# A change to a kernel

A Trainium2 kernel in raw Bass. Each change is traced through the code before it is run; then its result is given, and at the end why.

## The inputs

From the reference program:

~~~python
D_MODEL = 1024
BATCH = 1
SEQ = 256
DEPTH = 2
N_A_LAYERS = DEPTH // 2
N_B_LAYERS = DEPTH - N_A_LAYERS
SSM_EXPAND = 2
D_INNER = SSM_EXPAND * D_MODEL
SSM_HEAD_DIM = 64
SSM_HEADS = D_INNER // SSM_HEAD_DIM
SSM_GROUPS = 4
SSM_STATE = 128
CONV_WIDTH = 4
CHUNK = 256
CONV_DIM = D_INNER + 2 * SSM_GROUPS * SSM_STATE
SSM_IN_DIM = D_INNER + CONV_DIM + SSM_HEADS
MLA_HEADS = 16
QK_NOPE = 64
QK_ROPE = 32
V_HEAD = 64
Q_LORA = 384
KV_LORA = 256
ROPE_BASE = 10000.0
Q_BLOCK = 128
MLA_IN_DIM = Q_LORA + MLA_HEADS * V_HEAD
EPS = 1e-6
MIX_WIDTH = D_MODEL
ATT_WIDTH = MIX_WIDTH // 2
FOURIER_WIDTH = MIX_WIDTH - ATT_WIDTH
N_HEADS = 8
HEAD_DIM = ATT_WIDTH // (2 * N_HEADS)
V_HEAD_DIM = 2 * HEAD_DIM
N_FGROUPS = 4
FGROUP_DIM = FOURIER_WIDTH // N_FGROUPS
IN_COLS = 3 * ATT_WIDTH + FOURIER_WIDTH
D_FF = ((8 * D_MODEL + 3 * 256 - 1) // (3 * 256)) * 256
LN_EPS = 1e-5
SUBLN_EPS = 1e-5
ALPHA = (2.0 * DEPTH) ** 0.25
BETA = (8.0 * DEPTH) ** -0.25
LAMBDA_STD = 0.1
def setup_inputs(seed=0):
    out = dict(first_inputs(seed))
    for name, value in second_inputs(seed + 1).items():
        if name != "x":
            out[name + "_2"] = value
    return out
def setup_inputs(seed=0):
    import zlib
    import numpy as np
    out = dict(_drawn_inputs(seed))
    spreads = {}
    factors = {'g_pre': 4.7,
     'ssm_conv_b': 4.995,
     'ssm_g_out': 7.182,
     'kv_g_in': 8.0,
     'kv_g_latent': 8.0,
     'mla_g_q': 8.0,
     'g_final': 5.251,
     'ln_in_g_2': 5.166,
     'ln_in_b_2': 3.84,
     'lam_params_2': 2.725,
     'subln_g_2': 40.258,
     'b_f_2': 35.855,
     'ln1_g_2': 3.946,
     'ln1_b_2': 3.719,
     'ln2_g_2': 3.865,
     'ln2_b_2': 10.217}
    for name, (base, spread) in spreads.items():
        noise = np.random.default_rng([zlib.crc32(name.encode()), seed]).standard_normal(out[name].shape)
        drawn = base * np.exp(spread * noise) if base else spread * noise
        out[name] = __import__('jax').numpy.asarray(drawn.astype(out[name].dtype))
    for name, factor in factors.items():
        out[name] = (out[name] * factor).astype(out[name].dtype)
    return out
~~~

## The kernel

This version passes the check below. Parts that the changes do not touch are left out, as marked.

~~~python
import math
from contextlib import ExitStack
import numpy as np
import concourse.bass as bass
from concourse import mybir
F32 = mybir.dt.float32
F32R = mybir.dt.float32r
I32 = mybir.dt.int32
ACT = mybir.ActivationFunctionType
ALU = mybir.AluOpType
AX = mybir.AxisListType.X
P = 128
S = 256
T = S // P
D = 1024
KT = D // P
DEPTH = 2
D_INNER, SSM_HEADS, SSM_GROUPS, SSM_STATE, SSM_HD = 2048, 32, 4, 128, 64
CONV_DIM, CONV_W = D_INNER + 2 * SSM_GROUPS * SSM_STATE, 4
HPG = SSM_HEADS // SSM_GROUPS
GW = D_INNER // SSM_GROUPS
# ... lines 22 to 38 left out
FF_UNITS = D_FF // S
# ... lines 40 to 50 left out
def unit_plan():
    plan = [("bc", i) for i in range(4)] + [("xs", i) for i in range(8)]
# ... lines 53 to 56 left out
    for l in range(DEPTH):
# ... lines 58 to 60 left out
        for j in range(FF_UNITS + 2):
            if j < FF_UNITS:
                plan += [("gu", l, j, 0), ("gu", l, j, 1)]
            if j >= 2:
                plan += [("down", l, j - 2)]
    return plan
Z_SPLITS = {3: 2, 6: 3, 9: 4, 13: 5}
Z_LOWS = {4: 2, 8: 3, 11: 4, 15: 5}
# ... lines 69 to 85 stand in the diff
    GAINED["cq", _i] = ("g_pre1", 4 * _i, 4, Q_LORA)
for _i in range(4):
    GAINED["gate", _i] = ("g_pre1", 4 * (_i % 2), 4, 512)
UNITS = unit_plan()
NU = len(UNITS)
UNIT = {name: n for n, name in enumerate(UNITS)}
# ... lines 92 to 98 left out
def fourier_count(kind, g):
    return F_ORDER.index((kind, g)) + 1
def copied_count(g):
    return sum(1 for k_, _ in F_ORDER[:fourier_count("pq", g)] if k_ == "pq")
def fill_plan():
    plan = [(("x", j), "v") for j in range(4)]
    plan += [(("xs", i), "a") for i in range(8)]
    plan += [(("y", g, j), "v") for g in range(SSM_GROUPS) for j in range(2)]
# ... lines 107 to 126 left out
FILL = {name: n for n, (name, _) in enumerate(FILLS)}
# ... lines 128 to 146 left out
def build(nc, x, wstream, tables, vecs, rows, pos, wsmall, wf, params, out):
    with ExitStack() as ctx:
# ... lines 149 to 165 left out
        par = sb("par", [P, 2, 2, D])
# ... lines 167 to 172 left out
        arena = sb("arena", [P, 13312])
        ps = ctx.enter_context(nc.psum_tensor("ps", [P, 8, 512], F32))
        G = [ps[:, i, :] for i in range(4)]
        X = [ps[:, 4 + i, :] for i in range(2)]
        TP = [ps[:, 6 + i, :] for i in range(2)]
        def bank_of(f):
            return (TP + X)[f] if f < 4 else TP[f % 2]
# ... lines 180 to 202 left out
        ncl, ex, earg = sp[2], sp[3], sp[4][:, 0:32]
# ... lines 204 to 213 left out
        mv = scal(4)
        half_scale = scal(T)
        zb = arena[:, 0:4096].rearrange("p (t c) -> p t c", t=T)
        xsb = arena[:, 4096:8192].rearrange("p (t c) -> p t c", t=T)
        cbm = arena[:, 8192:9728].rearrange("p (g c) -> p g c", g=SSM_GROUPS)
# ... lines 219 to 225 stand in the diff
        idr = sb("idr", [P, 32], F32R)
        wsm = arena[:, 4096:4608].rearrange("p (k c) -> p k c", k=KT)
        xn = arena[:, 0:2048].rearrange("p (t c) -> p t c", t=T)
        junk = arena[:, 8192:10240].rearrange("p (t c) -> p t c", t=T)
        xsf = arena[:, 1024:2048].rearrange("p (r k c) -> p r k c", r=2, k=2)
        conv = arena[:, 3072:4096].rearrange("p (r c) -> p r c", r=4)
        qb = arena[:, 0:3072].rearrange("p (t c) -> p t c", t=T)
        kb = arena[:, 3072:6144].rearrange("p (t c) -> p t c", t=T)
        vb = arena[:, 6144:8192].rearrange("p (t c) -> p t c", t=T)
        gb = arena[:, 8192:10240].rearrange("p (t c) -> p t c", t=T)
        xn1 = arena[:, 6144:8192].rearrange("p (t c) -> p t c", t=T)
        cn = arena[:, 10240:10752].rearrange("p (t c) -> p t c", t=T)
        qn = arena[:, 10752:11520].rearrange("p (t c) -> p t c", t=T)
        qkr = arena[:, 10240:11264].rearrange("p (r c) -> p r c", r=2)
        smr = arena[:, 11264:12032].rearrange("p (r c) -> p r c", r=2)
        ptr = arena[:, 12032:12800].rearrange("p (r c) -> p r c", r=2)
        rtmp = arena[:, 12800:13312]
        qkt = arena[:, 0:2048].rearrange("p (k c) -> p k c", k=8)
        v2 = arena[:, 2048:3072].rearrange("p (t c) -> p t c", t=T)
        u2 = arena[:, 3072:4096].rearrange("p (t c) -> p t c", t=T)
        cw = arena[:, 4096:5120].rearrange("p (q k) -> p q k", q=2)
        pqr = arena[:, 11776:12800].rearrange("p (r q k) -> p r q k", r=2, q=2)
        dpr = arena[:, 5120:7168].rearrange("p (r c t k) -> p r c t k", r=2, c=2, t=T)
        dar = arena[:, 7168:8192].rearrange("p (r t k) -> p r t k", r=2, t=T)
        dpt = arena[:, 8192:9216].rearrange("p (r k) -> p r k", r=2)
        dsr = arena[:, 9216:10240].rearrange("p (r t k) -> p r t k", r=2, t=T)
        od = arena[:, 10240:11264].rearrange("p (t c) -> p t c", t=T)
        osq = arena[:, 11264:11776]
        wfs = arena[:, 12800:13312]
        sgr = arena[:, 0:1024].rearrange("p (r t c) -> p r t c", r=2, t=T)
        hfr = arena[:, 1024:2048].rearrange("p (r t c) -> p r t c", r=2, t=T)
        xsum = arena[:, 2048:4096].rearrange("p (t c) -> p t c", t=T)
# ... lines 258 to 263 left out
        first_rest, w_hi, w_lo_v, w_lo_p, w_used = sem("first_rest"), sem("w_hi"), sem("w_lo_v"), sem("w_lo_p"), sem("w_used")
# ... lines 265 to 268 left out
        dve_step, act_step, pool_step = sem("dve_step"), sem("act_step"), sem("pool_step")
# ... lines 270 to 279 left out
        cb_psum, cb_done = sem("cb_psum"), sem("cb_done")
        clh_hi, clh_done, ex_done, bc_psum, bounded, e_done, m_done = (
            sem("clh_hi"), sem("clh_done"), sem("ex_done"), sem("bc_psum"), sem("bounded"), sem("e_done"), sem("m_done"))
        xdt_done, xe_done, int_psum, int_read = (
            sem("xdt_done"), sem("xe_done"), sem("int_psum"), sem("int_read"))
        y_head, dx_done, y_raw, z_copied, z_silu = (
            sem("y_head"), sem("dx_done"), sem("y_raw"), sem("z_copied"), sem("z_silu"))
# ... lines 287 to 305 left out
        ln_mv, ln_rs, ln_done = sem("ln_mv"), sem("ln_rs"), sem("ln_done")
# ... lines 307 to 313 left out
            def until(self, name, ahead=AHEAD):
                while self.n < min(UNIT[name] + 1 + ahead, NU):
                    self.one(self.n)
                    self.n += 1
# ... lines 318 to 350 left out
        def _(pe):
# ... lines 352 to 363 left out
            def tile_products(name, t, ah, al, kts, nks, width, banks, first, last):
# ... lines 365 to 369 left out
                for i, k in enumerate(kts):
# ... lines 371 to 428 left out
            def keep_busy(bank, n):
                for _ in range(n):
                    pe.matmul(bank, ones[:, :], ones[:, :].unsqueeze(1).to_broadcast([P, 4, P]),
# ... lines 432 to 458 left out
            def group_products(g):
                if g < 2:
                    pe.wait_ge((cum_done, clh_done)[g], 1)
                else:
                    pe.wait_ge(cb_done, g - 1)
# ... lines 464 to 470 left out
            for i in range(12):
                if i >= 4:
                    pe.wait_ge(conv_done, 2 * (i - 3))
                name = ("bc", i) if i < 4 else ("xs", i - 4)
# ... lines 475 to 503 left out
            def z_piece(q, k):
                c, i, t = q // 4, q // 2 % 2, q % 2
                if k == 0 and i == 0:
                    if c == 0:
                        pe.wait_ge(conv_done, 2 * (9 + t))
                    elif c < 3:
                        pe.wait_ge(z_copied, T * (c - 1) + t + 1)
                    else:
                        pe.wait_ge(y_raw, T * 2 + t + 1)
                bank = G[t] if c < 3 else G[2 + t]
                s = unit_ready(("z", 2 * c + i))
                wh = whi[:, s, :].rearrange("p (k c) -> p k c", k=4)
                wl = wlo[:, s, :].rearrange("p (k c) -> p k c", k=4)
                h_ = ahi[:, 4 * i + k, t * P:(t + 1) * P]
                l_ = alo[:, 4 * i + k, t * P:(t + 1) * P]
                pe.matmul(bank, h_, wh[:, k, :], start=(i == 0 and k == 0), stop=False,
                          skip_group_check=True)
                pe.matmul(bank, h_, wl[:, k, :], start=False, stop=False, skip_group_check=True)
                mm = pe.matmul(bank, l_, wh[:, k, :], start=False, stop=(i == 1 and k == 3),
                               skip_group_check=True)
                if t == 1 and k == 3:
                    mm.then_inc(w_used, 1)
# ... lines 526 to 544 stand in the diff
                    mm = pe.matmul(bank[:, j * S:(j + 1) * S],
# ... lines 546 to 563 stand in the diff
                m = mring[:, h % MR, :]
                o = slice(h % HPG * SSM_HD, (h % HPG + 1) * SSM_HD)
                xc = slice(h * SSM_HD, (h + 1) * SSM_HD)
                b0, b1 = YB[g % 2]
# ... lines 568 to 571 left out
            def y_turn(g):
                pe.wait_ge(y_raw, T * SSM_GROUPS)
# ... lines 574 to 585 left out
            for p in range(PAIRS):
                if p % 4 == INTER_AT:
                    inter(p // 4)
                if p + 2 < PAIRS:
# ... lines 590 to 599 left out
            pe.wait_ge(m_done, PAIRS)
            pe.wait_ge(int_read, SSM_GROUPS)
            y_turn(1)
            def half_products(name, t, b, ah, al, kts, bank, first, last):
                s_ = first_half_ready(name)
                c = slice(b * 512, (b + 1) * 512)
                for i, k in enumerate(kts):
# ... lines 607 to 616 left out
            def acc_tail(stage, names, n0, ah_of, between):
# ... lines 618 to 620 left out
                for t, b, n in order:
# ... lines 622 to 624 left out
                    if (t, b, n) in between:
                        between[t, b, n]()
# ... lines 627 to 632 left out
            def acc_units(stage, names, ah_of, first_wait, skew, between):
# ... lines 634 to 636 left out
                for n, (name, kts, ready) in enumerate(names[:whole]):
# ... lines 638 to 640 left out
                acc_tail(stage, names, whole, ah_of, between)
# ... lines 642 to 657 left out
            def banks_free():
                pe.wait_ge(y_raw, T * SSM_GROUPS)
# ... lines 660 to 862 left out
            for l in range(DEPTH):
# ... lines 864 to 968 left out
                for h in range(NH + 1):
# ... lines 970 to 975 left out
                    for kind, g in fourier_steps(h):
                        fourier(kind, g)
# ... lines 978 to 989 left out
                for kind, g in fourier_steps(NH + 1):
                    fourier(kind, g)
                w_o_half(2, 0, 0)
                for kind, g in fourier_steps(NH + 2):
                    fourier(kind, g)
# ... lines 995 to 1011 left out
                lead_units([("gu", l, j, i) for j in range(2) for i in range(2)], ("hm", l),
                           [[X[0], X[1]], [G[0], G[1]]], 2 + 2 * l)
                def gate_up(j):
                    for i in range(2):
                        if i == 0:
                            pe.wait_ge(gu_done, T * (FF_UNITS * l + max(j, 3) - (j == 2) * 2))
                        streamed(("gu", l, j, i), ahi, alo, range(4 * i, 4 * i + 4), 4, 512,
# ... lines 1019 to 1040 left out
                between = {(0, 1, FF_UNITS - 3): lambda: ff_turn(FF_UNITS - 1)}
                if l + 1 < DEPTH:
                    between[1, 1, FF_UNITS - 3] = lambda: turn_tile_when(("h", l + 1), 0)
                acc_tail(3 + 2 * l, [None] * (FF_UNITS - 3) + tail, FF_UNITS - 3, lambda n: (bhi, blo), between)
        @block.scalar
        def _(act):
            step = [0]
            def link(ins):
                step[0] += 1
                ins.then_inc(act_step, 1)
                act.wait_ge(act_step, step[0])
# ... lines 1052 to 1066 left out
            def load_par(k):
# ... lines 1068 to 1073 left out
                act.dma_start(par[:, k % 2, 0:n, :], params[r, :].partition_broadcast(P)
# ... lines 1075 to 1079 left out
            def squares(n, src, width, wait=None, between=None, scale=None):
# ... lines 1081 to 1083 left out
                for t in range(T):
# ... lines 1085 to 1089 left out
                    if between:
                        between(t)
# ... lines 1092 to 1103 left out
            def tile_hi(name, t):
                for b in range(2):
                    f = FILL[(*name, t, b)]
                    act.wait_ge(tp_full, f + 1)
                    act.copy(ahi[:, 4 * b:4 * b + 4, t * P:(t + 1) * P],
                             TP[f % 2].rearrange("p (k c) -> p k c", k=4)).then_inc(tp_hi, 1)
# ... lines 1110 to 1112 left out
            split.until(("bc", 0), 0)
# ... lines 1114 to 1131 left out
            def last_taps(i):
                made(act, ("bc", i) if i < 4 else ("xs", i - 4))
# ... lines 1134 to 1150 left out
            def xs_out(i):
                f = FILL["xs", i]
                act.wait_ge(tp_full, f + 1)
                act.copy(xsb[:, :, i * S:(i + 1) * S], TP[f % 2].rearrange("p (t c) -> p t c", t=T)
                         ).then_inc(tp_a, 1)
            for i in range(12):
                split.until(("bc", i) if i < 4 else ("xs", i - 4))
# ... lines 1158 to 1174 left out
            xs_out(5)
            def z_copy(c):
                made(act, ("z", 2 * c + 1))
                for t in range(T):
# ... lines 1179 to 1185 stand in the diff
                        e_ = bank[:, j * S + t * P:j * S + (t + 1) * P]
                        ins = act.activation(e_, e_, ACT.Exp, bias=ncl[:, t * 32 + h:t * 32 + h + 1])
                ins.then_inc(e_done, 1)
            act.wait_ge(cb_psum, SSM_GROUPS)
            act.activation(ex[:, 0:32], earg, ACT.Exp)
            act.activation(ex[:, 32:64], clx[:, 1, 0, :], ACT.Exp).then_inc(ex_done, 1)
# ... lines 1192 to 1197 left out
            for p in range(2, PAIRS):
# ... lines 1199 to 1236 left out
            act.wait_ge(y_raw, T * SSM_GROUPS)
# ... lines 1238 to 1283 left out
            def mla_qk(h):
# ... lines 1285 to 1288 left out
                act.copy(qkr[0:QKD, h % 2, :], TP[f % 2][0:QKD, :]).then_inc(tp_a, 1)
# ... lines 1290 to 1340 left out
            for l in range(DEPTH):
# ... lines 1342 to 1380 left out
                def fourier_out(kind, g):
                    act.wait_ge(f_full, 2 * NG * l + fourier_count(kind, g))
                    if kind == "pq":
# ... lines 1384 to 1390 left out
                def diff_pt_out(h):
# ... lines 1392 to 1395 left out
                    act.copy(dpt[:, h % 2, :], TP[f % 2]).then_inc(tp_a, 1)
# ... lines 1397 to 1419 left out
                for h in (NH + 1, NH + 2):
                    for kind, g in fourier_steps(h):
                        fourier_out(kind, g)
                split.until(("gu", l, 0, 0), 0)
                for j in range(2):
                    halves_hi(("do", l, j), bhi, 2 * j, ("subln", 2 * l))
                split.until(("gu", l, 0, 1), 0)
                tile_hi(("hm", l), 0)
                split.until(("gu", l, 1, 1), 0)
# ... lines 1429 to 1434 left out
                for j in range(FF_UNITS):
                    stage_split(("gu", l, j, 1))
                    made(act, ("gu", l, j, 1))
# ... lines 1438 to 1442 left out
                    stage_split(("gu", l, j + 1, 1) if j + 1 < FF_UNITS else ("down", l, j - 1))
# ... lines 1444 to 1449 left out
        def _(dve):
            step = [0]
            def link(ins):
                step[0] += 1
                ins.then_inc(dve_step, 1)
                dve.wait_ge(dve_step, step[0])
            def split_one(u):
                dve.wait_ge(w_hi, u + 1)
                if UNITS[u] in GAINED:
                    gain, g0, n, w = GAINED[UNITS[u]]
                    for k in range(n):
                        c = slice(k * w, (k + 1) * w)
                        ins = dve.scalar_tensor_tensor(wlo[:, u % SPL, c], raw[:, u % RAW, c],
                                                       vcol(gain, g0 + k), whi[:, u % SPL, c].bitcast(F32),
                                                       ALU.mult, ALU.subtract)
# ... lines 1465 to 1469 left out
                dve.tensor_tensor(wlo[:, u % SPL, c], raw[:, u % RAW, c],
                                  whi[:, u % SPL, c].bitcast(F32), ALU.subtract).then_inc(w_lo_v, 1)
                if u >= UNIT[WHOLE_FROM]:
# ... lines 1473 to 1475 left out
                    dve.tensor_tensor(wlo[:, u % SPL, c], raw[:, u % RAW, c],
                                      whi[:, u % SPL, c].bitcast(F32), ALU.subtract).then_inc(w_lo_p, 1)
            split = Splitter(dve, split_one)
            def halves_lo(name, hi, lo, k0, gain=None, n=2, also=None):
# ... lines 1480 to 1482 left out
                if gain is None:
                    ins = dve.tensor_tensor(lo[:, k0:k0 + n, :],
                                            bank[:, 0:n * S].rearrange("p (k c) -> p k c", k=n),
                                            hi[:, k0:k0 + n, :].bitcast(F32), ALU.subtract)
                else:
                    for h_, l_, k_, g_, i_ in [(hi, lo, k0, *gain)] + (also or []):
                        for k in range(n):
                            ins = dve.scalar_tensor_tensor(
                                l_[:, k_ + k, :], bank[:, k * S:(k + 1) * S], vcol(g_, i_ + k),
                                h_[:, k_ + k, :].bitcast(F32), ALU.mult, ALU.subtract)
# ... lines 1493 to 1503 left out
            split.until(("bc", 0), 0)
# ... lines 1505 to 1507 left out
            def trig_first():
# ... lines 1509 to 1516 left out
                link(dve.tensor_scalar(turns, ang, 1.0 / (2 * math.pi), magic, ALU.mult, ALU.add))
                link(dve.tensor_scalar(turns, turns, magic, None, ALU.subtract))
# ... lines 1519 to 1521 left out
                link(dve.scalar_tensor_tensor(red, turns, -c1, ang, ALU.mult, ALU.add))
                link(dve.scalar_tensor_tensor(red, turns, -c2, red, ALU.mult, ALU.add))
                link(dve.scalar_tensor_tensor(red, turns, -c3, red, ALU.mult, ALU.add))
                dve.tensor_scalar(red, red, math.pi, -math.pi, ALU.min, ALU.max).then_inc(trig_pre, 1)
            def lam_first():
                lp = rowv("lam").rearrange("p (l f k) -> p l f k", l=DEPTH, f=4)
                for l in range(DEPTH):
                    for c in range(2):
                        link(dve.tensor_tensor(osq[:, 0:HD], lp[:, l, 2 * c, :], lp[:, l, 2 * c + 1, :],
                                               ALU.mult))
                        link(dve.tensor_reduce(lamv[:, 2 * l + c:2 * l + c + 1], osq[:, 0:HD], AX, ALU.add))
                dve.tensor_copy(lamv[:, 12:13], lamv[:, 0:1]).then_inc(lam_pre, 1)
            def trig_second():
                dve.wait_ge(trig_sin, 1)
                link(dve.tensor_tensor(trig[:, 4, :, :], trig[:, 3, :, :], trig[:, 3, :, :], ALU.mult))
                dve.tensor_scalar(trig[:, 4, :, :], trig[:, 4, :, :], -2.0, 1.0, ALU.mult, ALU.add
                                  ).then_inc(trig_done, 1)
                dve.wait_ge(lam_exp, 1)
                for l in range(DEPTH):
                    link(dve.tensor_scalar(lamv[:, 8 + l:9 + l], lamv[:, 5 + 2 * l:6 + 2 * l],
                                           lamv[:, 4 + 2 * l:5 + 2 * l], -lambda_init(l),
                                           ALU.subtract, ALU.add))
                    dve.tensor_scalar(vcol("subln", 2 * l, 2), vcol("subln", 2 * l, 2), 1.0 - lambda_init(l),
                                      None, ALU.mult)
            def dt_first():
                dve.wait_ge(row_in, 16)
                dve.wait_ge(dt_psum, 1)
                for t in range(T):
                    ins = dve.tensor_tensor(sp[2][:, t * 32:(t + 1) * 32], X[1][:, t * 32:(t + 1) * 32],
                                            rowv("dt_bias"), ALU.add)
# ... lines 1552 to 1555 left out
            def dt_ratio():
                dve.wait_ge(dt_exp, 1)
                link(dve.tensor_scalar(s1, e, 2.0, None, ALU.add))
# ... lines 1559 to 1562 left out
            def dt_series():
                for k in (15, 13, 11, 9):
                    link(dve.scalar_tensor_tensor(ac, ac, 1.0 / k, s2, ALU.add, ALU.mult))
            def dt_second():
                for k in (7, 5, 3):
                    link(dve.scalar_tensor_tensor(ac, ac, 1.0 / k, s2, ALU.add, ALU.mult))
                link(dve.scalar_tensor_tensor(ac, ac, 1.0, s1, ALU.add, ALU.mult))
                link(dve.scalar_tensor_tensor(dt, ac, 2.0, dt, ALU.mult, ALU.add))
# ... lines 1571 to 1576 left out
            def convolve(i):
                dve.wait_ge(tap_done, 2 * i + 2)
                for k in (2, 1, 0):
                    for n in (2 * i, 2 * i + 1):
# ... lines 1581 to 1585 left out
                        dve.scalar_tensor_tensor(acc, src, vcol("conv_w", CONV_W * ct + k), acc,
                                                 ALU.mult, ALU.add
                                                 ).then_inc(conv_step if k else conv_done, 1)
            def decay_inputs():
# ... lines 1590 to 1594 left out
                dve.tensor_tensor(earg, X[0][:, 64:96], clx[:, 0, 0, :], ALU.subtract)
                dve.tensor_copy(idr[0:32, :], ident[0:32, 0:32])
                dve.tensor_copy(idr[64:P, :], ident[64:P, 0:32])
                dve.tensor_copy(clh[64:P, :], ident[64:P, 0:1].to_broadcast([64, S]))
                dve.tensor_copy(idr[32:64, :], ident[32:64, 32:64]).then_inc(cum_done, 1)
            def decay_lows():
                dve.wait_ge(clh_hi, 1)
                dve.tensor_tensor(clh[32:64, :], X[1][32:64, 0:S], clh[32:64, :].bitcast(F32), ALU.subtract
                                  ).then_inc(clh_done, 1)
            def group_masks(g):
                dve.wait_ge(cb_psum, g + 1)
                dve.tensor_tensor(cbm[:, g, :], X[g % 2][:, 0:384], const("mask3"), ALU.mult
                                  ).then_inc(cb_done, 1)
            for i in range(12):
                split.until(("bc", i) if i < 4 else ("xs", i - 4))
# ... lines 1610 to 1619 left out
                    decay_inputs()
                if i == CUM_AT + 1:
                    decay_lows()
                if i in (CB_AT, CB_AT + 1):
# ... lines 1624 to 1630 stand in the diff
                dve.tensor_tensor(pair_bank(p), pair_bank(p), own.to_broadcast([P, 2, T, P]), ALU.min
                                  ).then_inc(bounded, 1)
            def mixw(p):
                dve.wait_ge(e_done, p + 1)
                if p >= MR // 2:
                    dve.wait_ge(y_head, 2 * p + 2 - MR)
                r = 2 * p % MR
                m = mring[:, r:r + 2, :].rearrange("p j (t c) -> p j t c", t=T)
# ... lines 1639 to 1658 stand in the diff
            bound(0)
            bound(1)
            mixw(0)
            mixw(1)
            split.until(("z", 1))
            bound(2)
            for p in range(PAIRS):
                if p >= 2:
                    mixw(p)
                if 3 <= p + 1 < PAIRS:
                    bound(p + 1)
                if p % 4 == INTER_AT + 1:
# ... lines 1671 to 1675 left out
            y_out(SSM_GROUPS - 1)
            def gate_y(g):
                c = slice(g * GW, (g + 1) * GW)
                for t in range(T):
                    dve.wait_ge(z_silu, T * g + t + 1)
                    dve.wait_ge(y_raw, T * g + t + 1)
# ... lines 1682 to 1713 left out
            def add_half(n, t, b, name, scale, dst):
# ... lines 1715 to 1719 left out
                dve.scalar_tensor_tensor(dst[:, t, c], res[:, t, c], scale, acc_bank(n, t, b), ALU.mult, ALU.add
                                         ).then_inc(acc_read, 1)
            def tile_lo(name, t):
                for b in range(2):
# ... lines 1724 to 1726 left out
                    dve.tensor_tensor(alo[a], TP[f % 2].rearrange("p (k c) -> p k c", k=4),
                                      ahi[a].bitcast(F32), ALU.subtract).then_inc(tp_v, 1)
# ... lines 1729 to 1766 left out
            def rotate(xa, xb_, t, heads):
                cos = trig[:, 4, t, :].unsqueeze(1).to_broadcast([P, heads, HR])
                sin = trig[:, 5, t, :].unsqueeze(1).to_broadcast([P, heads, HR])
# ... lines 1770 to 1774 left out
                dve.tensor_tensor(xa, xa, a, ALU.subtract)
                return dve.tensor_tensor(xb_, xb_, b, ALU.add)
# ... lines 1777 to 1780 left out
            for t in range(T):
                kd = kb[:, t, :].rearrange("p (h w) -> p h w", w=QKD)
                kr = krope[:, t * ROPE:(t + 1) * ROPE].rearrange("p (h w) -> p h w", h=1)
                dve.tensor_copy(kd[:, :, NOPE:QKD], kr.to_broadcast([P, MH, ROPE])).then_inc(k_rope, 1)
# ... lines 1785 to 1799 left out
            def mla_max(h):
# ... lines 1801 to 1804 left out
                for c, m in ((slice(0, S), 1), (slice(S, S + P), 0)):
                    ins = dve.tensor_tensor_reduce(r[:, c], X[h % 2][:, c], const("causal")[:, c],
                                                   -scale, BIG, ALU.add, ALU.min, nm[:, m:m + 1])
                ins.then_inc(s_max, 1)
            def mla_pt_out(h):
# ... lines 1810 to 1813 left out
                dve.tensor_copy(ptr[:, h % 2, :], TP[f % 2][:, 0:384]).then_inc(tp_v, 1)
# ... lines 1815 to 1819 left out
            def gate_second(t):
                dve.wait_ge(gate_tanh, t + 1)
                c = gb[:, t, 512:1024]
                dve.scalar_tensor_tensor(c, c, 1.0, G[2 + t], ALU.add, ALU.mult).then_inc(gate_done, 1)
# ... lines 1824 to 1827 left out
            def gate_o(q, t):
# ... lines 1829 to 1832 left out
                r_ = prc[:, MH * t + 4 * q:MH * t + 4 * q + 4].unsqueeze(2).to_broadcast([P, 4, VH])
# ... lines 1834 to 1861 left out
            def half_stats(t, b):
                st = bst.rearrange("p (t b s) -> p t b s", t=T, b=2)
                return dve.bn_stats(st[:, t, b, :], xsum[:, t, b * 512:(b + 1) * 512])
            def norm_half(n, t, b, name):
                add_half(n, t, b, name, ALPHA, xsum)
# ... lines 1867 to 1869 left out
                    link(ins)
            def variance(n, t, eps):
                st = bst.rearrange("p (t b s) -> p t b s", t=T, b=2)
# ... lines 1873 to 1889 stand in the diff
            def params_ready(k):
                dve.wait_ge(par_in[k % 2], 16 * (k // 2 + 1))
            def gained_half(t, b):
# ... lines 1893 to 1895 left out
                ins = dve.tensor_tensor(xsum[:, t, c], res[:, t, c], par[:, 0, 0, c], ALU.mult)
# ... lines 1897 to 1907 left out
            params_ready(0)
            params_ready(1)
            split.until(("vu", 0, 0), 0)
# ... lines 1911 to 1921 stand in the diff
            dscale = HD ** -0.5
            for l in range(DEPTH):
                split.until(("qk", l, 0), 0)
# ... lines 1925 to 1931 left out
                def scores_max(n):
# ... lines 1933 to 1936 left out
                    for t in range(T):
                        ins = dve.tensor_tensor_reduce(
                            dsr[:, n % 2, t, :], X[n % 2][:, t * S:(t + 1) * S],
                            const("dist")[:, t * S:(t + 1) * S], -dscale * 2.0 ** -(h + 1), BIG, ALU.add, ALU.min,
                            nmax[:, 2 * (n % 2) + t:2 * (n % 2) + t + 1])
                    ins.then_inc(ds_max, 1)
                def combine(h):
# ... lines 1944 to 1950 left out
                    for t in range(T):
                        ins = dve.scalar_tensor_tensor(dar[:, h % 2, t, :], dpr[:, h % 2, 1, t, :],
                                                       cf[:, t:t + 1], dpr[:, h % 2, 0, t, :],
                                                       ALU.mult, ALU.add)
                    ins.then_inc(da_done, 1)
                def fourier_lo(g):
                    dve.wait_ge(fy_hi, NG * l + g + 1)
                    dve.scalar_tensor_tensor(blo[:, 4 + g, :], FB[g][:, 0:S], vcol("b_f", 4 * l + g),
                                             bhi[:, 4 + g, :].bitcast(F32), ALU.add, ALU.subtract
# ... lines 1960 to 1962 left out
                for h in range(NH + 1):
                    if h + 1 < NH:
                        scores_max(2 * h + 2)
                    for kind, g in fourier_steps(h):
                        if kind == "fy":
# ... lines 1968 to 1976 left out
                for t in range(T):
                    dve.wait_ge(do_psum, NH * (l + 1))
                    o_ = od[:, t, :].rearrange("p (h w) -> p h w", w=VD)
                    link(dve.tensor_tensor(
                        o_, G[2 + t].rearrange("p (h w) -> p h w", w=VD),
                        drc.rearrange("p (h c t) -> p h c t", c=2, t=T)[:, :, 0, t].unsqueeze(2).to_broadcast([P, NH, VD]), ALU.mult))
                    link(dve.tensor_tensor(osq, od[:, t, :], od[:, t, :], ALU.mult))
                    dve.tensor_reduce(oss[:, NH * t:NH * t + NH], osq.rearrange("p (h w) -> p h w", w=VD),
                                      AX, ALU.add).then_inc(do_ss, 1)
                for t in range(T):
                    o_ = od[:, t, :].rearrange("p (h w) -> p h w", w=VD)
                    dve.wait_ge(do_rs, T * l + t + 1)
                    dve.tensor_tensor(
                        o_, o_, ors[:, NH * t:NH * t + NH].unsqueeze(2).to_broadcast([P, NH, VD]),
# ... lines 1991 to 1993 left out
                for i in range(2):
                    split.until(("gu", l, 0, i), 0)
                n, acc, out_unit = 1 + 2 * l, 2 + 2 * l, ("w_o", l, 1)
                params_ready(n + 1)
# ... lines 1998 to 2009 stand in the diff
                    split.until(name, min(AHEAD, UNIT["down", l, FF_UNITS - 1] - UNIT[name]))
                for j in range(FF_UNITS):
                    stage_split(("gu", l, j, 1))
# ... lines 2013 to 2019 left out
                    stage_split(("gu", l, j + 1, 1) if j + 1 < FF_UNITS else ("down", l, j - 1))
# ... lines 2021 to 2025 left out
                if more:
                    split.until(("vu", l + 1, 0), 0)
                params_ready(n + 1)
# ... lines 2029 to 2040 stand in the diff
                else:
                    stretch(n, 0)
# ... lines 2043 to 2048 stand in the diff
            step = [0]
            def link(ins):
                step[0] += 1
                ins.then_inc(pool_step, 1)
                pool.wait_ge(pool_step, step[0])
            def split_one(u):
# ... lines 2055 to 2060 left out
                pool.tensor_tensor(wlo[:, u % SPL, c], raw[:, u % RAW, c],
                                   whi[:, u % SPL, c].bitcast(F32), ALU.subtract).then_inc(w_lo_p, 1)
            split = Splitter(pool, split_one)
            def root(n, width, tiles=range(T)):
                for t in tiles:
                    pool.wait_ge(sq_done, T * n + t + 1)
                    c = slice(2 * n + t, 2 * n + t + 1)
                    link(pool.tensor_scalar(ssq[:, c], ssq[:, c], 1.0 / width, EPS, ALU.mult, ALU.add))
                    pool.tensor_tensor(rstd[:, c], ssq[:, c], neghalf[:, 0:1], ALU.pow
                                       ).then_inc(rs_done, 1)
            def root_ln(n, tiles=range(T)):
                for t in tiles:
                    pool.wait_ge(ln_mv, T * n + t + 1)
                    c = slice(30 + t, 31 + t)
                    pool.tensor_tensor(rstd[:, c], mv[:, 2 * t + 1:2 * t + 2], neghalf[:, 0:1], ALU.pow
# ... lines 2076 to 2082 stand in the diff
                                    vcol("kv_g", 0, KT).unsqueeze(2).to_broadcast([P, KT, 32]), ALU.mult))
            wsm4 = wsm.rearrange("p k (a c) -> p k a c", a=2)
            link(pool.tensor_copy(wst4[:, :, :, 0, :], wsm4))
            pool.tensor_tensor(wst4[:, :, :, 1, :], wsm4, wst4[:, :, :, 0, :].bitcast(F32),
                               ALU.subtract).then_inc(ws_done, 1)
            def by_head(ap):
                return ap.rearrange("p (h w) -> p h w", w=SSM_HD)
            def per_head(col):
                return col.unsqueeze(2).to_broadcast([P, HPG, SSM_HD])
            def inputs_of(g):
# ... lines 2093 to 2096 left out
                if g >= 2:
                    pool.wait_ge(y_raw, T * (g - 1))
                    pool.wait_ge(int_psum, g - 1)
                c = slice(g * GW, (g + 1) * GW)
                for t in range(T):
                    pool.tensor_tensor(by_head(dxr[:, g % 2, t, :]), by_head(xsb[:, t, c]),
                                       per_head(rowv("d_skip")[:, g * HPG:(g + 1) * HPG]), ALU.mult
                                       ).then_inc(dx_done, 1)
                for t in range(T):
                    pool.wait_ge(dx_done, T * g + t + 1)
                    pool.tensor_tensor(by_head(xsb[:, t, c]), by_head(xsb[:, t, c]),
                                       per_head(dt[:, t * 32 + g * HPG:t * 32 + (g + 1) * HPG]), ALU.mult
                                       ).then_inc(xdt_done, 1)
                pool.wait_ge(xdt_done, T * g + 1)
                pool.tensor_tensor(by_head(xer[:, g % 2, :]), by_head(xsb[:, 0, c]),
                                   per_head(ex[:, g * HPG:(g + 1) * HPG]), ALU.mult).then_inc(xe_done, 1)
            for i in range(12):
                split.until(("bc", i) if i < 4 else ("xs", i - 4))
# ... lines 2115 to 2122 left out
            for g in range(SSM_GROUPS):
# ... lines 2124 to 2128 left out
            for t in range(T):
                pool.wait_ge(sq_done, T * N_F + t + 1)
                a = ssq[:, 2 * N_F + t:2 * N_F + t + 1]
                pool.tensor_scalar(a, a, LN_EPS / D, LN_EPS * EPS, ALU.mult, ALU.add).then_inc(rs_done, 1)
                root_ln(0, (t,))
            for l in range(DEPTH):
                for t in range(T):
                    pool.wait_ge(do_ss, T * l + t + 1)
                    a = oss[:, NH * t:NH * t + NH]
                    link(pool.tensor_scalar(a, a, 1.0 / VD, LN_EPS, ALU.mult, ALU.add))
# ... lines 2139 to 2143 left out
for _f, (_name, _by) in enumerate(FILLS):
# ... lines 2145 to 2172 left out
def kernel(**inputs):
# ... lines 2174 to 2182 left out
    for n, name in enumerate(UNITS):
        kind, i = name[0], name[-1]
        if kind in ("bc", "xs"):
            a = tiles(w_in, 0, 8, D_INNER + (D_INNER if kind == "bc" else 0) + 256 * i, 256)
        elif kind == "z":
            a = tiles(w_in, 4 * (i % 2), 4, 512 * (i // 2), 512)
        elif kind == "ssm_out":
            a = tiles(g["ssm_w_out"][0], 2 * i, 2, 0, D)
        elif kind == "ckv":
            a = tiles(g["kv_w_down"], 0, 8, 0, KV_LORA)
        elif kind == "cq":
            a = tiles(mla_in, 4 * i, 4, 0, Q_LORA)
        elif kind == "gate":
            a = tiles(mla_in, 4 * (i % 2), 4, Q_LORA + 512 * (i // 2), 512)
        elif kind == "kv_up":
            a = tiles(g["kv_w_up"], 0, 2, D * i, D)
        elif kind == "uq":
            a = tiles(g["mla_w_uq"][0], 0, 3, 512 * i, 512)
        elif kind == "mla_out":
            a = tiles(g["mla_w_out"][0], 2 * i, 2, 0, D)
        elif kind == "qk":
            a = tiles(g["w_in_2"][name[1]], 0, 8, 256 * i, 256)
        elif kind == "vu":
            a = tiles(g["w_in_2"][name[1]], 4 * (i % 2), 4, 1024 + 512 * (i // 2), 512)
        elif kind == "w_o":
            a = tiles(g["w_o_2"][name[1]], 2 * i, 2, 0, D)
        elif kind == "gu":
# ... lines 2210 to 2241 left out
    for name, a in arrays.items():
        a = np.ascontiguousarray(a)
        feeds[f"in_{name}"] = a
        args.append(nc.dram_tensor(f"in_{name}", a.shape, mybir.dt.from_np(a.dtype),
                                   kind="ExternalInput").ap())
    args.append(nc.dram_tensor("out", (S, D), F32, kind="ExternalOutput").ap())
# ... lines 2248 to 2250 left out
~~~

## The check

Each version is built for the chip and then run in the instruction-level simulator with its race detector on. The run must end, and the outputs must be finite and agree with the reference within bounds. A version can fail by a data race, a semaphore race, a deadlock, NaN or inf, wrong values, a read of memory that it has not written, or a refusal by the build. The simulator fills memory that was never written with NaN and refuses most reads of bytes that still belong to an earlier tile. The race detector takes semaphore waits and drains, with what follows from them, as order. Queue order serves between TensorE's matmuls and transposes, except in the row-tile case below; on another engine it does not order a compute instruction's write after an earlier compute instruction's read, whatever the distance. It also counts as data races, when nothing orders them, two engines on one PSUM bank and 32-partition quadrant, reads included; two matmuls from different row tiles of one tiling mode into one bank and quadrant; and two Pool instructions in which different Q7 cores both read or both write the same 16 partitions, the cores being counted from each operand's start partition. A wait on an engine's compute instruction covers its earlier compute instructions. Most reads of SBUF or PSUM bytes last written under another tensor's name are refused, padding included.

## Change 1, to the kernel above

~~~diff
--- before.py
+++ after.py
@@ -69,17 +69,7 @@
 Z_COPY_AT = 8
 PAIRS = SSM_HEADS // 2
 MR = 6
-INTER_AT = 1
-def score_bank_uses():
-    uses = [("pair", 0), ("pair", 1)]
-    for p in range(PAIRS):
-        if p % 4 == INTER_AT:
-            uses += [("inter", p // 4)]
-        if p + 2 < PAIRS:
-            uses += [("pair", p + 2)]
-    return uses
-X_USES = score_bank_uses()
-X_USE = {use: n for n, use in enumerate(X_USES)}
+INTER_AT = 2
 WHOLE_FROM = ("ssm_out", 1)
 GAINED = {("ckv", 0): ("kv_g", 0, 8, KV_LORA)}
 for _i in range(2):
@@ -219,7 +209,6 @@
         bct = arena[:, 9728:11776].rearrange("p (k c) -> p k c", k=8)
         mring = arena[:, 9728:9728 + MR * S].rearrange("p (r c) -> p r c", r=MR)
         xer = arena[:, 11264:12288].rearrange("p (r c) -> p r c", r=2)
-        yin = arena[:, 12288:12800]
         dxr = par[:, 1].rearrange("p r (t c) -> p r t c", t=T)
         cumt = sb("cumt", [64, S])
         clh = sb("clh", [P, S], F32R)
@@ -526,19 +515,14 @@
             def z_half(q):
                 for k in range(4):
                     z_piece(q, k)
-            def score_bank(use):
-                n = X_USE[use]
-                if n < 2:
-                    pe.wait_ge(cb_done, 3 + n)
+            def score_bank(p):
+                if p < 2:
+                    pe.wait_ge(cb_done, 3 + p)
                 else:
-                    kind, i = X_USES[n - 2]
-                    if kind == "pair":
-                        pe.wait_ge(m_done, i + 1)
-                    else:
-                        pe.wait_ge(int_read, i + 1)
-                return X[n % 2]
+                    pe.wait_ge(m_done, p - 1)
+                return X[p % 2]
             def cum_rows(p):
-                bank = score_bank(("pair", p))
+                bank = score_bank(p)
                 if p == 0:
                     pe.wait_ge(clh_done, 1)
                 for j in range(2):
@@ -546,18 +530,21 @@
                                    idr[:, 2 * p + j:2 * p + j + 1].to_broadcast([P, P]), clh[:, :],
                                    start=True, stop=True, skip_group_check=True)
                 mm.then_inc(bc_psum, 1)
+            YB = [[G[2], G[3]], [TP[0], TP[1]]]
             def inter(g):
-                bank = score_bank(("inter", g))
+                if g >= 1:
+                    pe.wait_ge(y_raw, T * g)
                 pe.wait_ge(xe_done, g + 1)
-                pe.matmul(bank, cbm[:, g, P:S], xer[:, g % 2, :], start=True, stop=True
+                pe.matmul(YB[(g + 1) % 2][0], cbm[:, g, P:S], xer[:, g % 2, :], start=True, stop=True
                           ).then_inc(int_psum, 1)
-            YB = [[G[2], G[3]], [TP[0], TP[1]]]
             def scan_head(h):
                 g = h // HPG
                 if h % HPG == 0:
                     pe.wait_ge(xdt_done, T * (g + 1))
                     if g == 0:
                         pe.wait_ge(conv_done, 24)
+                    if g >= 1:
+                        pe.wait_ge(int_read, g)
                     if g >= 2:
                         pe.wait_ge(y_raw, T * (g - 1))
                 pe.wait_ge(m_done, h // 2 + 1)
@@ -1179,7 +1166,7 @@
                     act.copy(zb[:, t, c * GW:(c + 1) * GW], G[t]).then_inc(z_copied, 1)
             def decays(p):
                 act.wait_ge(bounded, p + 1)
-                bank = X[X_USE["pair", p] % 2]
+                bank = X[p % 2]
                 for j in range(2):
                     h = 2 * p + j
                     for t in range(T):
@@ -1624,7 +1611,7 @@
                     group_masks(2 * (i - CB_AT))
                     group_masks(2 * (i - CB_AT) + 1)
             def pair_bank(p):
-                return X[X_USE["pair", p] % 2].rearrange("p (j t c) -> p j t c", j=2, t=T)
+                return X[p % 2].rearrange("p (j t c) -> p j t c", j=2, t=T)
             def bound(p):
                 dve.wait_ge(bc_psum, p + 1)
                 own = clx[:, :, 0, 2 * p:2 * p + 2].rearrange("p t h -> p h t").unsqueeze(3)
@@ -1639,20 +1626,20 @@
                 c = cbm[:, p // 4, :].rearrange("p (b c) -> p b c", b=3)[:, 0:3:2, :]
                 dve.tensor_tensor(m, pair_bank(p), c.unsqueeze(1).to_broadcast([P, 2, T, P]), ALU.mult
                                   ).then_inc(m_done, 1)
+            YB = ((G[2], G[3]), (TP[0], TP[1]))
             def carry(g):
                 dve.wait_ge(ex_done, 1)
                 dve.wait_ge(int_psum, g + 1)
-                bank = X[X_USE["inter", g] % 2]
-                dve.tensor_tensor(yin.rearrange("p (h w) -> p h w", w=SSM_HD),
-                                  bank.rearrange("p (h w) -> p h w", w=SSM_HD),
-                                  ex[:, 32 + g * HPG:32 + (g + 1) * HPG].unsqueeze(2).to_broadcast(
-                                      [P, HPG, SSM_HD]), ALU.mult).then_inc(int_read, 1)
+                bank = YB[(g + 1) % 2][0]
+                b_ = bank.rearrange("p (h w) -> p h w", w=SSM_HD)
+                link(dve.tensor_tensor(b_, b_, ex[:, 32 + g * HPG:32 + (g + 1) * HPG].unsqueeze(2).to_broadcast(
+                    [P, HPG, SSM_HD]), ALU.mult))
+                dve.wait_ge(dx_done, T * (g + 1))
+                dve.tensor_tensor(dxr[:, g % 2, 1, :], bank, dxr[:, g % 2, 1, :], ALU.add).then_inc(int_read, 1)
                 dve.wait_ge(int_read, g + 1)
-                dve.wait_ge(dx_done, T * (g + 1))
-                link(dve.tensor_tensor(dxr[:, g % 2, 1, :], dxr[:, g % 2, 1, :], yin, ALU.add))
             def y_out(g):
                 dve.wait_ge(y_head, (g + 1) * HPG)
-                b = ((G[2], G[3]), (TP[0], TP[1]))[g % 2]
+                b = YB[g % 2]
                 for t in range(T):
                     dve.tensor_tensor(xsb[:, t, g * GW:(g + 1) * GW], b[t], dxr[:, g % 2, t, :], ALU.add
                                       ).then_inc(y_raw, 1)
@@ -1873,17 +1860,12 @@
                 link(dve.bn_aggr(mv[:, 2 * t:2 * t + 2], st[:, t, :, :]))
                 dve.tensor_scalar(mv[:, 2 * t + 1:2 * t + 2], mv[:, 2 * t + 1:2 * t + 2], eps, None, ALU.add
                                   ).then_inc(ln_mv, 1)
-            def centre(n, t, b):
-                c = slice(b * 512, (b + 1) * 512)
-                link(dve.scalar_tensor_tensor(xsum[:, t, c], xsum[:, t, c], mv[:, 2 * t:2 * t + 1],
-                                              par[:, (n + 1) % 2, 0, c], ALU.subtract, ALU.mult))
-            def stretch(n, t, between=None):
+            def centre(n, t):
+                link(dve.scalar_tensor_tensor(xsum[:, t, :], xsum[:, t, :], mv[:, 2 * t:2 * t + 1],
+                                              par[:, (n + 1) % 2, 0, :], ALU.subtract, ALU.mult))
+            def stretch(n, t):
+                dve.wait_ge(ln_rs, T * n + t + 1)
                 for b in range(2):
-                    centre(n, t, b)
-                    if b == 0:
-                        if between:
-                            between()
-                        dve.wait_ge(ln_rs, T * n + t + 1)
                     c = slice(b * 512, (b + 1) * 512)
                     dve.scalar_tensor_tensor(res[:, t, c], xsum[:, t, c], rstd[:, 30 + t:31 + t],
                                              par[:, (n + 1) % 2, 1, c], ALU.mult, ALU.add).then_inc(ln_done, 1)
@@ -1911,11 +1893,13 @@
             gained_half(0, 0)
             gained_half(0, 1)
             first_variance(0)
+            centre(0, 0)
             stretch(0, 0)
             gained_half(1, 0)
             tile_lo(("h", 0), 0)
             gained_half(1, 1)
             first_variance(1)
+            centre(0, 1)
             stretch(0, 1)
             tile_lo(("h", 0), 1)
             split.until(("vu", 0, 1), 0)
@@ -1998,12 +1982,15 @@
                 norm_half(acc, 0, 0, out_unit)
                 norm_half(acc, 0, 1, out_unit)
                 variance(n, 0, LN_EPS)
+                centre(n, 0)
                 stretch(n, 0)
                 norm_half(acc, 1, 0, out_unit)
                 tile_lo(("hm", l), 0)
                 norm_half(acc, 1, 1, out_unit)
                 variance(n, 1, LN_EPS)
-                stretch(n, 1, lambda: split.until(("gu", l, 1, 0), 0))
+                centre(n, 1)
+                split.until(("gu", l, 1, 0), 0)
+                stretch(n, 1)
                 split.until(("gu", l, 1, 1), 0)
                 tile_lo(("hm", l), 1)
                 def stage_split(name):
@@ -2029,12 +2016,14 @@
                 norm_half(acc, 0, 0, out_unit)
                 norm_half(acc, 0, 1, out_unit)
                 variance(n, 0, LN_EPS)
+                centre(n, 0)
                 if more:
                     stretch(n, 0)
                     norm_half(acc, 1, 0, out_unit)
                     tile_lo(("h", l + 1), 0)
                     norm_half(acc, 1, 1, out_unit)
                     variance(n, 1, LN_EPS)
+                    centre(n, 1)
                     stretch(n, 1)
                     tile_lo(("h", l + 1), 1)
                     split.until(("vu", l + 1, 1), 0)
@@ -2043,6 +2032,7 @@
                     norm_half(acc, 1, 0, out_unit)
                     norm_half(acc, 1, 1, out_unit)
                     variance(n, 1, LN_EPS)
+                    centre(n, 1)
                     stretch(n, 1)
         @block.gpsimd
         def _(pool):
@@ -2076,7 +2066,7 @@
                                        ).then_inc(ln_rs, 1)
             pool.wait_ge(const_set, 1)
             root(N_X, D)
-            split.until(("bc", 0), 0)
+            split.until(("bc", 0), 1)
             pool.wait_ge(wsm_in, 16)
             pool.wait_ge(vec_in, 16)
             link(pool.tensor_tensor(wsm[:, :, 32:64], wsm[:, :, 32:64],
~~~

### Trace

1. Hunks in order.
- `INTER_AT` goes 1 to 2, and the `X_USES`/`X_USE` tables go.
- `yin` (arena 12288:12800) goes.
- `score_bank(p)` now rotates X[0]/X[1] by pair only, on `cb_done` and `m_done`.
- `inter(g)` writes `YB[(g+1)%2][0]`, that is TP[0], G[2], TP[0], G[2], with a `y_raw` wait. `scan_head` gains an `int_read` wait.
- `decays` and `pair_bank` use `X[p % 2]`.
- `carry` scales the PSUM bank in place and adds it into `dxr[:, g%2, 1]`. `y_out` uses the shared `YB`.
- `centre` covers the whole row and moves out of `stretch`. Its callers change, the one with a split between included.
- Pool: `split.until(("bc", 0), 1)` instead of 0.

2. Score banks. Pairs 0 and 1 wait `cb_done` 3 and 4. `group_masks(g)` reads X[g%2], so the last read of X[0] is g=2 (count 3) and of X[1] is g=3 (count 4). Both are covered. Pair p>=2 waits `m_done >= p-1`. `mixw(p-2)` is increment p-1 and the last reader of X[p%2]; p=2 waits 1, p=8 waits 7, p=15 waits 14. PE, ACT and DVE all index `X[p % 2]`. At PE trip p, `cum_rows(p+2)` needs `mixw(p)`, which needs `cum_rows(p)`, issued two trips earlier. No cycle arises here.

3. `inter` against the scan banks. Group g's heads write `YB[g%2]`, and `inter(g)` uses the other pair's first bank.
- g=1 at p=6 writes G[2] after `y_raw >= 2`, so `y_out(0)` has read G[2] and G[3].
- g=2 at p=10 writes TP[0] after `y_raw >= 4`.
- g=3 at p=14 writes G[2] after `y_raw >= 6`.
- The following `scan_head` of group g+1 reuses that bank and waits `int_read >= g+1`: h=8 waits 1, h=24 waits 3. `carry` raises `int_read` on its last bank read, so write-after-read is closed for both banks. For g >= 2 the other bank of the pair is covered by the older `y_raw` wait.

4. `first_mm` effects. `inter` sets `start=True` and clears the written bits only of its own bank. The Skill's PSUM page limits the clear to that 2 KiB bank and the quadrants written. Group g's sums lie in the other pair, so none of their bits are cleared. Afterwards `inter` leaves bits set over 512 columns. Before the change, groups g>=2 likewise met a bank with columns set by group g-2, so a scan start must already reset them. The start lines of the scan are left out.

5. Is there a cycle through `y_raw`? PE at p=4g+2 stands at `inter(g)` until `y_out(g-1)`. `y_out(g-1)` needs `y_head` 8g, from heads through p=4g-1, already issued. PE has also issued `cum_rows` through pair 4g+3, so DVE can run `mixw(4g+2)` and `bound(4g+3)`. `bound(4g+4)` in DVE trip 4g+3 would need `cum_rows(4g+4)`, which comes after `inter(g)`. So `y_out(g-1)` must stand in DVE trip 4g+2 or earlier. Those lines (1671-1675) are left out; the printed ones show no cycle.

6. Does `scan_head` waiting on `int_read` close a loop? Head 8g at p=4g needs `carry(g-1)`, guarded by `p % 4 == INTER_AT + 1`, trip 4g-1. That trip's `bound(4g)` needs `cum_rows(4g)`, issued at PE trip 4g-2. `carry(g-1)` needs `int_psum` g from PE trip 4g-2, and `dx_done` 2g from Pool. For g=2 as an `inputs_of` argument, Pool waits `y_raw` 2 and `int_psum` 1, both earlier. No cycle.

7. First write of TP[0] by `inter(0)`, at p=2. TP[0] last held an even xs fill: FILL numbers x as 0-3 and xs as 4-11, so xs 6 is f=10, TP[0]. `xs_out(6)` on ACT must be finished. `inter(0)` waits `xe_done` 1. The printed ACT order puts `xs_out(5)` before `ex_done`, which `carry` waits on and `ex` supplies to Pool. The place of `xs_out(6)` is left out (perhaps lines 1192-1197). PE has also passed heads 2 and 3, hence `m_done >= 2`, hence `e_done >= 2` and every ACT instruction before `decays(1)`. If `xs_out(6)` precedes `decays(1)` the order is complete; the printed lines do not settle it, and they show no failure either.

8. G[2] against z. `z_piece` with c<3 uses G[0] and G[1]. With c=3 it uses G[2+t] after `y_raw >= 5`, which `inter(3)` and `carry(3)` could outlive. z for c=3 needs units 6 and 7. `Z_SPLITS` and `Z_LOWS` reach only unit 5, at pairs 13 and 15, so units 6 and 7 appear to belong after the loop. After the loop PE waits `int_read, SSM_GROUPS`, which orders `carry(3)` before any later G[2] write. For TP[0], `y_turn(1)` has its own `pe.wait_ge(y_raw, T * SSM_GROUPS)`.

9. `carry` operands. The first operation reads one PSUM tensor and `ex` from SBUF and writes fp32 PSUM; the second reads PSUM and `dxr` from SBUF. One PSUM input each and 4-byte writes are legal. `link` orders the scaled write before the second read, and `dx_done` T*(g+1) orders Pool's `dxr` write. The final `wait_ge(int_read, g + 1)` orders the add before `y_out(g)`. Each bank is reread by DVE alone, since PE waits. Pool's rewrite of `dxr[g%2]` for g+2 waits `y_raw` T*(g+1), after `y_out(g)`. Arithmetic is unchanged: `d_skip*x + ex*inter`.

10. `centre`/`stretch`. `centre(n, t)` reads `mv[2t]`, written by the linked `bn_aggr`, and `par[(n+1)%2, 0]`, for which `params_ready(n+1)` stands earlier (`params_ready(1)` for n=0). It is linked, so both halves of `stretch` see the result. `stretch` waits `ln_rs` T*n+t+1 before reading `rstd`. `ln_done` still rises twice per tile. Every printed caller of `stretch` has one `centre` before it: t=0 and t=1 at n=0, after attention, and in both branches after the feed-forward, where t=0 is centred above the `if`. The split between `centre(n, 1)` and `stretch(n, 1)` keeps its place before the `ln_rs` wait, so no new circular wait. `res` overwritten in the second half was read earlier; the linked `bn_aggr` and `centre` cover those reads.

11. Pool's earlier split. `until(("bc",0), 1)` handles units 0 and 1 before `ws_done`. Can unit 1's high part depend on `ws_done`? ACT handles unit 0 first; its next lines (1114-1131) are left out. The dt chain runs `ws_done`, PE, `dt_psum`, DVE, `dt_exp`; if ACT waited on it before splitting unit 1, a deadlock would follow. ACT's loop shows `split.until` at the top of trip 0 with the default ahead. Pool's own order over units is unchanged, so counts stay consistent.

12. Leftovers. No printed line still names `yin` or `X_USE`, and the freed arena words gain no reader.

13. Weighing. Score rotation, bank reuse, `carry` and the norms all close. Three places rest on lines left out: `y_out`'s trip, `xs_out(6)`, and ACT before unit 1. The riskiest new access is `inter` writing a bank the scan owns, closed by `pe.wait_ge(y_raw, T * g)` and the new `pe.wait_ge(int_read, g)`. The forecast is a pass, with a race on TP[0] or a deadlock as what remains.

Verdict before the run: it passes the check (chance of passing: 77 in 100).

### Result

The version failed with a data race.

~~~text
PsumBankConflict: PSUM bank conflict (core 0): PE WRITE(ps) and the earlier DVE WRITE(ps) both use PSUM bank 2, partitions 0-31, and nothing orders them: the earlier instruction is DVE instruction #184 and engine PE is only synchronized with DVE instructions through #183.
Prior Instruction I-7924 : DVE TensorTensor wait:S[int_psum]>=4 out=[dt.float32@ps_set+1024:[[4096, 128], [1, 512]]] in=[dt.float32@ps_set+1024:[[4096, 128], [1, 512]], dt.float32@small_set+472:[[960, 128], [1, 8], [0, 64]]] op=AluOpType.mult  update:S[dve_step]++1
Current Instruction I-1295 :  PE Matmult wait:S[w_lo_p]>=19 out=[dt.float32@ps_set+1024:[[4096, 128], [1, 512]]] in=[dt.float32r@whi_set+4096:[[8192, 128], [1, 512]], dt.float32r@ahi_set:[[2048, 128], [1, 128]]] start_tensor_calc=True stop_tensor_calc=False tile_size=(128, 128) tile_position=(0, 0) 
~~~

## Trying a fix

Bank 2 is G[2]. The DVE write, which waits `int_psum` 4, is the in-place multiply of `carry(3)`, since `inter(3)` now writes `YB[0][0]`. The PE write is the opening matmul of `z_piece(12, 0)`: `w_lo_p>=19` is unit 18, `("z", 6)`, and bank 2 is its `G[2 + t]` with t=0. That piece waits only `y_raw` T*2+t+1 = 5, `y_out(2)`'s read of G[2], an earlier use. The new `inter` and `carry` lines made G[2] busy once more, until `int_read` 4. Step 8 assumed that the piece follows the wait after the loop; the message shows that it does not. A repair must order the piece after `carry(3)`'s last bank read. The c=3 branch is the place, because every such piece passes it. G[3] gains no use, and `y_turn` has its waits.

~~~diff
--- before.py
+++ after.py
@@ -500,4 +500,5 @@
                     else:
                         pe.wait_ge(y_raw, T * 2 + t + 1)
+                        pe.wait_ge(int_read, SSM_GROUPS)
                 bank = G[t] if c < 3 else G[2 + t]
                 s = unit_ready(("z", 2 * c + i))
~~~

`int_read` 4 comes with the last read of G[2] in `carry(3)`, so both its instructions precede the z write. The new risk is a deadlock. `carry(3)` stands in DVE trip 15 behind `mixw(15)`, which needs `cum_rows(15)` from PE trip 13 and `y_head` 26 from PE trip 12. The message puts the piece after `inter(3)`, hence after both. Left-out splits or a second hidden race remain possible, but look unlikely. Chance of passing: 88 in 100.

The patched version passed the check.

The run confirms that nothing else fails under the check; the patched version was not run on a chip. The patch cures the fault, giving up any overlap of that z product with `carry(3)`. "every such piece passes it" is false: the wait stands under `k == 0 and i == 0`, and later pieces follow in queue order. Unit 18 as `("z", 6)` rests on left-out plan lines, and the deadlock argument rests on lines left out as well: the place of `carry(3)` in DVE trip 15 (lines 1671 to 1675) and the increments of `y_head`. No other place needs mending.

## Why change 1 failed

Two unordered engines on one PSUM bank and quadrant are a conflict, by the message and the Trainium skill's PSUM page, which gives a hardware error and wrong data when accesses coincide. Before the change `inter` lived in the X banks, so `y_out(2)` was the last DVE use of G[2] before the z piece. By the code, a `start=True` matmul landing before `carry(3)` would also overwrite the inter-chunk term. A chip would be exposed to harm; not run.

The trace in hindsight. Step 8 made the deciding error. It noted that c=3 waits only `y_raw >= 5`, "which `inter(3)` and `carry(3)` could outlive", then closed on "units 6 and 7 appear to belong after the loop". Placement was inferred from `Z_SPLITS` and `Z_LOWS` and never established.

The printed guard argues the other way. Once past the post-loop `pe.wait_ge(int_read, SSM_GROUPS)`, `y_turn(1)` opens with `pe.wait_ge(y_raw, T * SSM_GROUPS)`, which is 8, so a wait for 5 or 6 would be idle after it. A guard of 5 suggests that c=3 can run before that point.

Step 9 repeats the error in "Each bank is reread by DVE alone, since PE waits": true for the scan heads, not for c=3. Step 3 followed only `scan_head` as the next user of the bank, so its "write-after-read is closed for both banks" is false for G[2] after `carry(3)`, which no later scan head follows. Step 13 carries this on: it says that bank reuse closes, and its three open places leave out where c=3 runs.

The doubts left in steps 7 and 11, on TP[0] and on Pool's earlier split, concern lines that the patched version keeps; it passed, so neither was a fault under the check.

To carry over. When a change gives a PSUM bank a new last user, list every later access to that bank by another engine, and test whether the waits before that access still cover that last user. A guard tuned to an early count suggests that the writer runs early.
